# A change to a kernel

A Trainium2 kernel in Tile. Each change is traced through the code before it is run; then its result is given, and at the end why.

## The inputs

From the reference program:

~~~python
D_MODEL = 2048
BATCH = 1
SEQ = 256
DEPTH = 1
GRID_W = 64
D_ATTN = D_MODEL // 2
HEAD_DIM = 128
N_ATTN_HEADS = D_ATTN // HEAD_DIM
WIN_R = 8
WIN_C = 16
D_REC = D_MODEL - D_ATTN
REC_BLOCKS = 8
REC_BLOCK_W = D_REC // REC_BLOCKS
CONV_W = 4
C_RG = 8.0
D_IN_PROJ = 3 * D_ATTN + 2 * D_REC
D_FF = -(-8 * D_MODEL // (3 * 256)) * 256
D_PLE = 256
EPS = 1e-6
NEG_INF = -1e9
kernel_name = "hymba_natten_rglru_sandwich_encoder"
_drawn_inputs = setup_inputs
def setup_inputs(seed: int = 0) -> dict:
    key = jax.random.key(seed)
    ks = jax.random.split(key, 32)
    f32 = jnp.float32
    def nrm(k, shape, scale):
        return jax.random.normal(k, shape, f32) * scale
    def gain(k, n):
        return 1.0 + 0.02 * jax.random.normal(k, (DEPTH, n), f32)
    u = jax.random.uniform(ks[10], (DEPTH, 2, D_REC), f32, minval=0.9, maxval=0.999)
    a0 = u ** (1.0 / C_RG)
    lam = jnp.log(a0) - jnp.log1p(-a0)
    return {
        "x": nrm(ks[0], (BATCH, SEQ, D_MODEL), 1.0),
        "p": nrm(ks[1], (DEPTH, BATCH, SEQ, D_PLE), 1.0),
        "g_mix_pre": gain(ks[2], D_MODEL),
        "w_in": nrm(ks[3], (DEPTH, D_MODEL, D_IN_PROJ), D_MODEL ** -0.5),
        "rpb": nrm(ks[4], (DEPTH, N_ATTN_HEADS, 2 * WIN_R - 1, 2 * WIN_C - 1), 0.02),
        "conv_w": nrm(ks[5], (DEPTH, CONV_W, D_REC), CONV_W ** -0.5),
        "conv_b": nrm(ks[6], (DEPTH, D_REC), 0.01),
        "w_rg_a": nrm(ks[7], (DEPTH, 2, REC_BLOCKS, REC_BLOCK_W, REC_BLOCK_W), REC_BLOCK_W ** -0.5),
        "b_rg_a": nrm(ks[8], (DEPTH, 2, D_REC), 0.01),
        "w_rg_i": nrm(ks[9], (DEPTH, 2, REC_BLOCKS, REC_BLOCK_W, REC_BLOCK_W), REC_BLOCK_W ** -0.5),
        "b_rg_i": nrm(ks[11], (DEPTH, 2, D_REC), 0.01),
        "lam": lam,
        "g_attn_out": gain(ks[12], D_ATTN),
        "g_rec_out": gain(ks[13], D_REC),
        "w_out": nrm(ks[14], (DEPTH, D_ATTN + D_REC, D_MODEL), (D_ATTN + D_REC) ** -0.5),
        "g_mix_post": gain(ks[15], D_MODEL),
        "g_ffn_pre": gain(ks[16], D_MODEL),
        "w_ffn_gate": nrm(ks[17], (DEPTH, D_MODEL, D_FF), D_MODEL ** -0.5),
        "w_ffn_up": nrm(ks[18], (DEPTH, D_MODEL, D_FF), D_MODEL ** -0.5),
        "w_ffn_down": nrm(ks[19], (DEPTH, D_FF, D_MODEL), D_FF ** -0.5),
        "g_ffn_post": gain(ks[20], D_MODEL),
        "g_ple_pre": gain(ks[21], D_MODEL),
        "w_ple_gate": nrm(ks[22], (DEPTH, D_MODEL, D_MODEL), D_MODEL ** -0.5),
        "w_ple_proj": nrm(ks[23], (DEPTH, D_PLE, D_MODEL), D_PLE ** -0.5),
        "g_ple_post": gain(ks[24], D_MODEL),
    }
def setup_inputs(seed=0):
    import zlib
    import numpy as np
    out = dict(_drawn_inputs(seed))
    spreads = {}
    factors = {'rpb': 5.932,
     'b_rg_a': 31.33,
     'b_rg_i': 8.0,
     'g_attn_out': 17.079,
     'g_rec_out': 16.081,
     'g_mix_post': 3.761,
     'g_ffn_pre': 3.951,
     'g_ffn_post': 19.011,
     'g_ple_pre': 32.015,
     'g_ple_post': 25.097}
    for name, (base, spread) in spreads.items():
        noise = np.random.default_rng([zlib.crc32(name.encode()), seed]).standard_normal(out[name].shape)
        drawn = base * np.exp(spread * noise) if base else spread * noise
        out[name] = __import__('jax').numpy.asarray(drawn.astype(out[name].dtype))
    for name, factor in factors.items():
        out[name] = (out[name] * factor).astype(out[name].dtype)
    return out
~~~

## The kernel

This version passes the check below. Parts that the changes do not touch are left out, as marked.

~~~python
from contextlib import ExitStack
import numpy as np
import concourse.bass as bass
import concourse.tile as tile
from concourse import mybir
from concourse._compat import with_exitstack
from concourse.masks import make_identity
F32 = mybir.dt.float32
F32R = mybir.dt.float32r
AF = mybir.ActivationFunctionType
ALU = mybir.AluOpType
AX = mybir.AxisListType
P = 128
S = 256
NT = S // P
D = 2048
KD = D // P
DA = 1024
H = 8
DR = 1024
NB = 8
DFF = 5632
DP = 256
N = 512
# ... lines 25 to 30 left out
SCALE = 128 ** -0.5
# ... lines 32 to 39 left out
    VEC_COLS[_n] = (_at, _w)
    _at += _w
NVEC = _at
# ... lines 43 to 56 stand in the diff
        self.free = {k: [0.0] * n for k, n in slots.items()}
# ... lines 58 to 69 stand in the diff
            except StopIteration:
                self.tasks.remove(task)
# ... lines 72 to 77 stand in the diff
        if isinstance(task.op, Event):
# ... lines 79 to 84 stand in the diff
        s = max(self.clk[eng], task.ready)
        if take:
            if not self.free[take]:
                return None
            s = max(s, min(self.free[take]))
        if tables and self.tables not in tables:
            s += self.TABLE
        return s
    def _best(self, idle):
        best = None
        for task in list(self.tasks):
# ... lines 96 to 107 stand in the diff
            self.free[take].remove(min(self.free[take]))
        if tables and self.tables not in tables:
# ... lines 110 to 123 stand in the diff
        while event.t is None:
            b = self._best(True)
            assert b is not None, [(t.gen.__name__, t.op) for t in self.tasks]
            self._run(*b)
        return event.t
    def main(self, cost, *after):
        t = max([self.clk["pe"]] + [self.reach(e) for e in after])
        self.clk["pe"] = max(t, self.clk["pe"]) + cost
COPY = None
EXP, SIG, SQRT, GELU, SILU = ("e",), ("s",), ("q",), ("g",), ("u",)
TANH = ("e", "s")
def act(n, tables=COPY, take=None, give=None):
    return ("act", 0.15 + 0.00082 * n, tables, take, give)
def dve(n, take=None, give=None):
    return ("dve", 0.08 + 0.00104 * n, None, take, give)
def pe(cost, take=None, give=None):
    return ("pe", cost, None, take, give)
def dma(kb, take=None):
    return ("dma", kb / 340.0, None, take, None)
@with_exitstack
def layer(ctx: ExitStack, tc: tile.TileContext, a: dict, out: bass.AP):
    nc = tc.nc
    const = ctx.enter_context(tc.tile_pool(name="const", bufs=1))
    wp = ctx.enter_context(tc.tile_pool(name="wp", bufs=W_BUFS))
    at = ctx.enter_context(tc.tile_pool(name="at", bufs=1))
    ps = ctx.enter_context(tc.tile_pool(name="ps", bufs=4, space=bass.MemoryType.PSUM))
    plan = Plan(wr=R_BUFS, w=W_BUFS, sm=SM_BUFS, ev=1, mid=2, bt=2)
# ... lines 151 to 153 left out
        return ps.tile([P, 2, S], F32, tag="sm", name=name, bufs=SM_BUFS)
    def raw_tile():
        return wp.tile([P, 2, N], F32, tag="wr", name="wr", bufs=R_BUFS)
# ... lines 157 to 162 left out
    eps = const.tile([P, 1], F32, name="eps")
    nc.gpsimd.memset(eps, EPS)
    def col(name, i):
        c = VEC_COLS[name][0] + i
        return vec[:, c : c + 1]
# ... lines 168 to 170 left out
    def split(hi, lo, src, n, give=None):
        yield act(n)
        nc.scalar.copy(hi, src)
        yield dve(n, give=give)
        nc.vector.tensor_tensor(out=lo, in0=src, in1=f32(hi), op=ALU.subtract)
    def gained_split(hi, lo, src, g, give=None):
        yield act(S)
        nc.scalar.activation(hi, src, AF.Copy, scale=g)
        yield dve(S, give=give)
# ... lines 180 to 183 left out
        yield pe(0.44, take="sm")
        tr = bank("tr")
# ... lines 186 to 191 left out
    def mm3(o, lh, ll, rh, rl, start, stop):
        nc.tensor.matmul(o, lh, rh, start=start, stop=False)
        nc.tensor.matmul(o, lh, rl, start=False, stop=False)
        nc.tensor.matmul(o, ll, rh, start=False, stop=stop)
    def rstd_of(ss, n, dst, tmp):
        yield act(ss.shape[-1], SQRT)
        nc.scalar.activation(tmp, ss, AF.Sqrt, bias=eps, scale=1.0 / n)
        yield dve(ss.shape[-1])
        nc.vector.reciprocal(dst, tmp)
    def done(event):
        event.t = plan.now
    def hT_pair(n):
        return (
            at.tile([P, KD, S], F32R, tag="hT_hi", name=f"{n}_hi"),
            at.tile([P, KD, S], F32R, tag="hT_lo", name=f"{n}_lo"),
        )
    def big(i, n, dt=F32R):
        return at.tile([P, 8, S], dt, tag=f"big{i}", name=n)
    class Act:
        def __init__(self, pairs):
            self.at = {}
            self.ev = [Event() for _ in range(pairs)]
        def blocks(self, hi, lo, base, n, first=0):
            for i in range(n):
                self.at[base + i] = (hi[:, first + i, :], lo[:, first + i, :])
    class Chunk:
        def __init__(self, post, before=None):
            self.post, self.before, self.accs, self.free = post, before, None, Event()
    tiles = []
    segs = []
    def seg(chunk, w, n0, lhs, ks, first=True, last=True, after=None):
        s = (chunk, lhs, ks, first, last, after, len(tiles))
        for k, _ in ks:
            tiles.append((w, k, n0))
        segs.append(s)
    raws, his, los = {}, {}, {}
    ev_raw, ev_hi, ev_lo = {}, {}, {}
    extra_loads = {}
    big_w = {}
    def load_stream():
        for i, (w, k, n0) in enumerate(tiles):
# ... lines 233 to 235 left out
            yield dma(512, take="wr")
            raws[i] = raw_tile()
            nc.sync.dma_start(
# ... lines 239 to 246 stand in the diff
                yield act(2 * N)
                his[i], los[i] = big_w[i][0](), big_w[i][1]()
            else:
                yield act(2 * N, take="w")
                his[i] = wp.tile([P, 2, N], F32R, tag="wh", name="wh")
                los[i] = wp.tile([P, 2, N], F32R, tag="wl", name="wl")
            nc.scalar.copy(his[i], raws[i])
# ... lines 254 to 259 stand in the diff
                out=los[i], in0=raws.pop(i), in1=f32(his[i]), op=ALU.subtract
# ... lines 261 to 269 stand in the diff
                st, sp = start and j == 0, stop and j == 1
# ... lines 271 to 276 stand in the diff
            plan.reach(opened[-2].free)
        opened.append(chunk)
        chunk.accs = [ps.tile([P, N], F32, tag="acc", name=f"acc{t}") for t in range(NT)]
    def run_seg(s):
        chunk, lhs, ks, first, last, after, i0 = s
        if after:
            after()
        if first:
# ... lines 285 to 298 stand in the diff
            plan.add(chunk.post(chunk), plan.clk["pe"] + plan.SEM)
            plan.run()
# ... lines 301 to 314 stand in the diff
                xs[k], a["xT"][2 * k * P : (2 * k + 2) * P, :].rearrange("(k p) s -> p k s", p=P)
# ... lines 316 to 332 stand in the diff
                yield from gained_split(
                    hT_hi[:, b, :], hT_lo[:, b, :], xs[k][:, j, :], col("g_mix_pre", b)
                )
            done(hT.ev[k])
# ... lines 337 to 348 stand in the diff
    ev_c8 = Event()
    def decay():
        lam = cols("lam")
        la = [const.tile([P, 16], F32, name=f"la{i}") for i in range(4)]
# ... lines 353 to 385 left out
        yield dve(16)
        nc.vector.tensor_scalar(out=c8, in0=c8, scalar1=C_RG, scalar2=None, op0=ALU.mult)
        done(ev_c8)
# ... lines 389 to 398 stand in the diff
        nc.gpsimd.memset(xp[:, :, 0:2], 0.0)
        nc.gpsimd.memset(xp[:, :, S + 2 : S + 4], 0.0)
        t1["xp"] = xp
        for n in ("xc",):
            t1[n] = p1.tile([P, 2, S], F32, name=n)
        for n in ("xch", "xcl"):
            t1[n] = p1.tile([P, 2, S], F32R, name=n)
        for n in ("r", "ig", "av", "th"):
            t1[n] = p1.tile([P, 2, 2, S], F32, name=n)
        for n in ("gh", "gl"):
            t1[n] = p1.tile([P, 8, P], F32R, name=n)
        for n in ("qh", "ql", "kh", "kl"):
            t1[n] = p1.tile([P, HB, S], F32R, name=n)
# ... lines 412 to 428 stand in the diff
        for t in range(NT):
            yield act(N, tables, take="ev" if t == 0 else None)
            if e is None:
# ... lines 432 to 435 left out
    ev_rec = [Event() for _ in range(5)]
    def xr_post(hf):
        def post(ch):
            e = yield from evac(ch, AF.Copy, COPY)
            if hf:
                yield ev_rec[hf]
            xp = t1["xp"]
            for b in range(0, HB, 2):
                tr = yield from transposed(e, b)
                if b == 2:
                    plan.free["ev"].append(plan.now)
                yield act(2 * S, give="sm")
                nc.scalar.copy(xp[:, b : b + 2, 2 : S + 2], tr)
            for u in range(2):
                yield from rec_unit(hf * HB + 2 * u, xp[:, 2 * u : 2 * u + 2, :])
            done(ev_rec[hf + 1])
        return post
    def load_gates(b0, raw, here):
        yield dma(512)
        for z in range(2):
            for i, wn in enumerate(("w_rg_a", "w_rg_i")):
                nc.sync.dma_start(
# ... lines 458 to 468 stand in the diff
        for b in range(2):
            for j in range(4):
                w = col("conv_w", j * 8 + b0 + b)
# ... lines 472 to 477 left out
                else:
                    nc.vector.scalar_tensor_tensor(
                        out=xc[:, b, :], in0=xp[:, b, j : j + S], scalar=w, in1=xc[:, b, :],
                        op0=ALU.mult, op1=ALU.add,
# ... lines 482 to 488 stand in the diff
                yield pe(0.66, take="sm")
                pg[z] = bank("pg")
                for c in range(2):
# ... lines 492 to 494 left out
            for z in range(2):
                for c in range(2):
                    yield act(S, SIG, give="sm" if c else None)
# ... lines 498 to 503 stand in the diff
                for c in range(2):
                    w = z * 8 + b0 + c
                    yield act(S, tab)
# ... lines 507 to 543 stand in the diff
        nc.tensor.matmul(pb[:, 0, :], ones, ss, start=True, stop=True)
        rb = const.tile([P, S], F32, name=f"rb_{name}")
        yield act(S, SQRT, give="sm")
        nc.scalar.activation(rb, pb[:, 0, :], AF.Sqrt, bias=eps, scale=1.0 / DA)
# ... lines 548 to 559 stand in the diff
                    plan.free["ev"].append(plan.now)
# ... lines 561 to 611 stand in the diff
    def load_biases():
        for h in range(H):
            yield dma(256, take="bt")
# ... lines 615 to 625 stand in the diff
                sl = slice(t * P, (t + 1) * P)
# ... lines 627 to 633 stand in the diff
            nc.vector.tensor_reduce(
                out=st[:, 0, :], in_=pr, op=ALU.max, axis=AX.X, negate=True
            )
            for t in range(NT):
                yield act(S, EXP)
                nc.scalar.activation(
                    pr[:, t, :], pr[:, t, :], AF.Exp, bias=st[:, 0, t : t + 1],
                    accum_out=st[:, 1, t : t + 1],
# ... lines 642 to 644 left out
            for t in range(NT):
                yield dve(S // 2)
                nc.vector.tensor_scalar(
# ... lines 648 to 658 stand in the diff
            if g:
                yield ev_att[0]
            for t in range(NT):
                r = rstd_x[:, t : t + 1]
                yield act(N)
                nc.scalar.activation(vh[:, t, :], ch.accs[t], AF.Copy, scale=r)
            for t in range(NT):
                r = rstd_x[:, t : t + 1]
                yield dve(N)
                nc.vector.scalar_tensor_tensor(
                    out=vl[:, t, :], in0=ch.accs[t], scalar=r, in1=f32(vh[:, t, :]),
# ... lines 670 to 689 stand in the diff
            nc.vector.tensor_scalar(
                out=attnT[:, h, :], in0=po[:, 0, :], scalar1=col("g_attn_out", h), scalar2=None,
                op0=ALU.mult,
            )
            yield act(S, give="sm")
# ... lines 695 to 714 stand in the diff
                out=attnT[:, sl, :], in0=attnT[:, sl, :],
                in1=ra[:, None, :].to_broadcast([P, 2, S]), op=ALU.mult,
            )
            yield from split(at_hi[:, sl, :], at_lo[:, sl, :], attnT[:, sl, :], 2 * S)
            done(mixT.ev[b // 2])
    O_Q, O_K, O_V, O_X, O_G = 0, DA, 2 * DA, 3 * DA, 3 * DA + DR
    KS = [(k, k) for k in range(0, KD, 2)]
# ... lines 722 to 734 stand in the diff
            plan.reach(e)
        p1_ctx.close()
        rs = ctx.enter_context(tc.tile_pool(name="rs", bufs=1))
        t2["pool"] = rs
        for n in ("h", "mg", "ple"):
            t2[n] = rs.tile([P, NT, D], F32, name=n)
        t2["pTh"] = rs.tile([P, 2, S], F32R, name="pTh")
# ... lines 742 to 746 left out
    ev_gain = {}
    def load_gain(n):
        yield dma(1024)
        g = t2["pool"].tile([P, D], F32, tag="gain", name=f"gain_{n}")
        nc.sync.dma_start(g, a[n].to_broadcast([P, D]))
        t2["gain"] = g
    def load_p2():
# ... lines 754 to 764 stand in the diff
    class Sub:
        def __init__(self, name, gain, gname):
            self.name, self.gname = name, gname
            self.ss = const.tile([P, NT, 4], F32, name=f"ss_{name}")
            self.chunks = [Event() for _ in range(4)]
            ev_gain[name] = Event()
            self.gain = gain
# ... lines 772 to 778 stand in the diff
                    yield dve(N)
                    nc.vector.tensor_tensor(out=mg[:, t, sl], in0=src, in1=mg[:, t, sl], op=ALU.add)
                    src = mg[:, t, sl]
                yield act(N)
                junk = rs.tile([P, N], F32, tag="junk", name="junk", bufs=2)
# ... lines 784 to 794 stand in the diff
    def next_norm(sub, nxt, rstd, ev_rstd, g_next):
        for e in sub.chunks:
            yield e
# ... lines 798 to 800 left out
        tot, rt, ro = small(f"tot_{n}"), small(f"rt_{n}"), small(f"ro_{n}")
        yield dve(64)
        nc.vector.tensor_reduce(out=tot, in_=sub.ss, op=ALU.add, axis=AX.X)
        yield from rstd_of(tot, D, ro, rt)
        yield ev_h
# ... lines 806 to 812 stand in the diff
                nc.vector.scalar_tensor_tensor(
                    out=h[:, t, sl], in0=mg[:, t, sl], scalar=ro[:, t : t + 1], in1=h[:, t, sl],
# ... lines 815 to 821 stand in the diff
                yield act(N)
                junk = t2["pool"].tile([P, N], F32, tag="junk", name="junk", bufs=2)
                nc.scalar.activation(junk, h[:, t, sl], AF.Square, accum_out=ssh[:, t, c : c + 1])
        tot, rt = small(f"toth_{n}"), small(f"rth_{n}")
# ... lines 826 to 833 left out
        sl = slice(c * N, (c + 1) * N)
# ... lines 835 to 852 left out
    mix = Sub("mix", "g_mix_post", "g_ffn_pre")
    hF = Act(KD // 2)
    rstd_f, ev_rf = small("rstd_f"), Event()
    def sub_post(sub, c, add=False, after=None):
        def post(ch):
            yield from sub.chunk(c, ch, add)
            if c == 3:
                plan.add(after(), plan.now)
        return post
    def after_mix():
# ... lines 863 to 875 stand in the diff
    hP = Act(KD // 2)
    rstd_p, ev_rp = small("rstd_p"), Event()
    es = {}
    def gate_post(f):
        def post(ch):
# ... lines 881 to 912 left out
        def __init__(self, name):
            super().__init__(KD // 2)
            self.name, self.halves = name, {}
# ... lines 916 to 939 left out
    for part, (f0, f1) in enumerate(parts):
# ... lines 941 to 945 left out
        for c in range(4):
            last = part == len(parts) - 1
            post = sub_post(ffn, c, True, after_ffn) if last else down_post(part, c)
            seg(Chunk(post), "w_ffn_down", c * N, mid,
                [(f0 * 4 + k, k) for k in range(0, (f1 - f0) * 4, 2)])
# ... lines 951 to 962 stand in the diff
        junk = rs.tile([P, N], F32, tag="junk", name="junk", bufs=2)
        nc.scalar.activation(junk, e, AF.Square, accum_out=ple.ss[:, t, c : c + 1])
        yield dve(N)
        nc.vector.tensor_tensor(out=t2["mg"][:, t, sl], in0=e, in1=t2["gain"][:, sl], op=ALU.mult)
    def gated_post(c):
        def post(ch):
            yield ev_rp
            yield ev_gain["ple"]
            for t in range(NT):
                yield from ple_piece(c, ch, t)
            done(ch.free)
# ... lines 974 to 984 stand in the diff
            yield dve(N)
            nc.vector.scalar_tensor_tensor(
                out=h[:, t, sl], in0=mg[:, t, sl], scalar=ro, in1=h[:, t, sl],
# ... lines 988 to 991 left out
    last = Chunk(None)
    for c in range(3):
        seg(Chunk(gated_post(c)), "w_ple_gate", c * N, hP, KS)
    seg(last, "w_ple_gate", 3 * N, hP, KS)
# ... lines 996 to 1001 stand in the diff
            i = 2 * (n // 2) + part
            if i not in bw:
                bw[i] = big(i, f"bw{i}").rearrange("p (w k m) s -> p w k (m s)", w=2, k=2)
            return bw[i][:, n % 2, :, :]
        return f
    ev_big = Event()
# ... lines 1008 to 1016 stand in the diff
        for n, s in enumerate(segs[:-1]):
            run_seg(s)
            if n == len(segs) - 5:
                ev_big.t = plan.clk["pe"]
        chunk, lhs, ks, _, _, _, i0 = segs[-1]
        open_chunk(chunk)
# ... lines 1023 to 1031 stand in the diff
            plan.reach(e)
    assert not plan.tasks, [t.op for t in plan.tasks]
def kernel(**inputs):
# ... lines 1035 to 1072 left out
~~~

## The check

Each version is built for the chip and then run in the instruction-level simulator with its race detector on. The run must end, and the outputs must be finite and agree with the reference within bounds. A version can fail by a data race, a semaphore race, a deadlock, NaN or inf, wrong values, a read of memory that it has not written, or a refusal by the build. The simulator fills memory that was never written with NaN and refuses most reads of bytes that still belong to an earlier tile. Tile gives a tile its slot at its first write; tiles of one tag take their slots in the order in which the code first writes them, while other ready work may be reordered; a deadlock over slots is found when the kernel is built. The race detector takes semaphore waits and drains, with what follows from them, as order. Queue order serves between TensorE's matmuls and transposes, except in the row-tile case below; on another engine it does not order a compute instruction's write after an earlier compute instruction's read, whatever the distance. It also counts as data races, when nothing orders them, two engines on one PSUM bank and 32-partition quadrant, reads included; two matmuls from different row tiles of one tiling mode into one bank and quadrant; and two Pool instructions in which different Q7 cores both read or both write the same 16 partitions, the cores being counted from each operand's start partition. A wait on an engine's compute instruction covers its earlier compute instructions. Most reads of SBUF or PSUM bytes last written under another tensor's name are refused, padding included.

## Change 1, to the kernel above

~~~diff
--- before.py
+++ after.py
@@ -43,14 +43,16 @@
 W_BUFS = 4
 R_BUFS = 4
 SM_BUFS = 4
+LATE = 0.8
 class Event:
     t = None
 class Task:
-    def __init__(self, gen, ready):
-        self.gen, self.ready, self.op = gen, ready, None
+    def __init__(self, gen, ready, late):
+        self.gen, self.ready, self.sure, self.late, self.op = gen, ready, ready, late, None
 class Plan:
     SEM = 0.15
     TABLE = 1.3
+    LATENCY = 2.0
     MARGIN = 0.4
     def __init__(self, **slots):
         self.clk = {"act": 0.0, "dve": 0.0, "pe": 0.0, "dma": 0.0}
@@ -58,12 +60,12 @@
         self.tables = None
         self.tasks = []
         self.now = 0.0
-    def add(self, gen, ready=0.0):
-        t = Task(gen, ready)
+    def add(self, gen, ready=0.0, late=0.0):
+        t = Task(gen, ready, late)
         self.tasks.append(t)
         self._next(t)
-    def _next(self, task):
-        self.now = task.ready
+    def _next(self, task, now=None):
+        self.now = task.ready if now is None else now
         while True:
             try:
                 task.op = next(task.gen)
@@ -72,6 +74,7 @@
                 return
             if isinstance(task.op, Event) and task.op.t is not None:
                 task.ready = self.now = max(task.ready, task.op.t)
+                task.sure = max(task.sure, task.op.t)
                 continue
             return
     def _start(self, task):
@@ -79,6 +82,7 @@
             if task.op.t is None:
                 return None
             task.ready = max(task.ready, task.op.t)
+            task.sure = max(task.sure, task.op.t)
             self._next(task)
             return self._start(task) if task in self.tasks else None
         eng, _, tables, take, _ = task.op
@@ -96,12 +100,16 @@
             s = self._start(task)
             if s is None:
                 continue
-            if task.op[0] == "pe" and not idle and s + self.MARGIN > self.clk["pe"] + 1e-9:
-                if max(task.ready, 0.0) + self.MARGIN > self.clk["pe"]:
+            if not idle:
+                if task.op[0] == "pe":
+                    if task.sure + self.MARGIN > self.clk["pe"] or s > self.clk["pe"]:
+                        continue
+                elif s >= self.clk["pe"]:
                     continue
-            if best is None or s < best[0] - 0.05:
-                best = (s, task)
-        return best
+            late = task.late() if callable(task.late) else task.late
+            if best is None or s + late < best[0] - 0.05:
+                best = (s + late, s, task)
+        return best and best[1:]
     def _run(self, s, task):
         eng, cost, tables, take, give = task.op
         if take:
@@ -110,14 +118,17 @@
             self.tables = tables[0]
         end = s + cost
         self.clk[eng] = end
-        task.ready = end + (2.0 if eng == "dma" else self.SEM)
+        task.ready = s if eng == "dma" else end + self.SEM
+        task.sure = end - self.MARGIN if eng == "pe" else task.ready
+        if eng == "pe" and not give:
+            task.ready = end
         if give:
             self.free[give].append(task.ready)
-        self._next(task)
+        self._next(task, end + self.LATENCY if eng == "dma" else None)
     def run(self):
         while True:
             b = self._best(False)
-            if b is None or b[0] >= self.clk["pe"]:
+            if b is None:
                 return
             self._run(*b)
     def reach(self, event):
@@ -239,8 +250,12 @@
                 raws[i], a[w][k * P : (k + 2) * P, n0 : n0 + N].rearrange("(k p) n -> p k n", p=P)
             )
             done(ev_raw[i])
+    at_hi, at_lo, at_pe = [0], [0], [0]
+    def lateness(at):
+        return LATE if at[0] - at_pe[0] >= 2 else -LATE
     def hi_stream():
         for i in range(len(tiles)):
+            at_hi[0] = i
             yield ev_raw[i]
             if i in big_w:
                 yield big_w[i][2]
@@ -254,6 +269,7 @@
             done(ev_hi[i])
     def lo_stream():
         for i in range(len(tiles)):
+            at_lo[0] = i
             yield ev_hi[i]
             yield dve(2 * N, give="wr")
             nc.vector.tensor_tensor(
@@ -261,9 +277,10 @@
             )
             done(ev_lo[i])
     MM = 0.216
-    def products(i, kx, lhs, accs, ts, start, stop):
-        wh, wl = his[i], los[i]
+    def products(i, kx, lhs, accs, ts, start, stop, *after):
         for j in range(2):
+            plan.main(6 * MM * len(ts) / NT, ev_lo[i], lhs.ev[kx // 2], *after)
+            wh, wl = his[i], los[i]
             hi, lo = lhs.at[kx + j]
             for t in ts:
                 sl = slice(t * P, (t + 1) * P)
@@ -271,6 +288,14 @@
                 nc.tensor.matmul(accs[t], hi[:, sl], wh[:, j, :], start=st, stop=False)
                 nc.tensor.matmul(accs[t], hi[:, sl], wl[:, j, :], start=False, stop=False)
                 nc.tensor.matmul(accs[t], lo[:, sl], wh[:, j, :], start=False, stop=sp)
+            at_pe[0] = max(at_pe[0], i)
+            if j:
+                free_w(i)
+            plan.run()
+    def free_w(i):
+        if i not in keep:
+            plan.free["w"].append(plan.clk["pe"])
+    keep = set()
     opened = []
     def open_chunk(chunk):
         if len(opened) >= 2:
@@ -285,14 +310,10 @@
             open_chunk(chunk)
         for n, (_, kx) in enumerate(ks):
             i = i0 + n
-            before = [ev_lo[i], lhs.ev[kx // 2]]
-            if first and n == 0 and len(opened) > 2:
-                before.append(opened[-3].free)
-            plan.main(12 * MM, *before)
-            products(i, kx, lhs, chunk.accs, range(NT), first and n == 0, last and n == len(ks) - 1)
-            plan.free["w"].append(plan.clk["pe"])
+            before = [opened[-3].free] if first and n == 0 and len(opened) > 2 else []
+            products(i, kx, lhs, chunk.accs, range(NT), first and n == 0,
+                     last and n == len(ks) - 1, *before)
             his.pop(i), los.pop(i)
-            plan.run()
         if last:
             if chunk.before:
                 chunk.before()
@@ -301,14 +322,11 @@
     hT = Act(KD // 2)
     hT_hi, hT_lo = hT_pair("hT0")
     hT.blocks(hT_hi, hT_lo, 0, KD)
-    sp_ctx = ExitStack()
-    sp = sp_ctx.enter_context(tc.tile_pool(name="sp", bufs=1))
-    xs, ev_xs = [], [Event() for _ in range(KD // 2)]
-    xn, ev_xn = [], [Event() for _ in range(NT)]
-    for k in range(KD // 2):
-        xs.append(sp.tile([P, 2, S], F32, name=f"xs{k}"))
-    for t in range(NT):
-        xn.append(sp.tile([P, D], F32, name=f"xn{t}"))
+    xs_half = [big(i, f"xs{i}", F32) for i in range(2)]
+    xs = [xs_half[k // 4][:, 2 * (k % 4) : 2 * (k % 4) + 2, :] for k in range(KD // 2)]
+    ev_xs = [Event() for _ in range(KD // 2)]
+    xn = [big(2 + t, f"xn{t}", F32).rearrange("p k s -> p (k s)") for t in range(NT)]
+    ev_xn = [Event() for _ in range(2 * NT)]
     def load_xs(k):
         def f():
             nc.sync.dma_start(
@@ -316,17 +334,18 @@
             )
             done(ev_xs[k])
         return (256, f)
-    def load_xn(t):
+    def load_xn(i):
         def f():
-            nc.sync.dma_start(xn[t], a["x"][t * P : (t + 1) * P, :])
-            done(ev_xn[t])
-        return (1024, f)
+            t, c = i // 2, slice(i % 2 * DA, (i % 2 + 1) * DA)
+            nc.sync.dma_start(xn[t][:, c], a["x"][t * P : (t + 1) * P, c])
+            done(ev_xn[i])
+        return (512, f)
     for k in range(KD // 2):
         extra_loads.setdefault(k, []).append(load_xs(k))
-    for t in range(NT):
-        extra_loads.setdefault(8 + t, []).append(load_xn(t))
-    def make_hT():
-        for k in range(KD // 2):
+    for i in range(2 * NT):
+        extra_loads.setdefault(8 + i, []).append(load_xn(i))
+    def make_hT(odd):
+        for k in range(odd, KD // 2, 2):
             yield ev_xs[k]
             for j in range(2):
                 b = 2 * k + j
@@ -337,12 +356,17 @@
     rstd_x = const.tile([P, NT], F32, name="rstd_x")
     ev_x = Event()
     def norm_x():
-        ss = const.tile([P, NT], F32, name="ss_x")
-        for t in range(NT):
-            yield ev_xn[t]
-            yield act(D)
-            nc.scalar.activation(xn[t], xn[t], AF.Square, accum_out=ss[:, t : t + 1])
-        yield from rstd_of(ss, D, rstd_x, const.tile([P, NT], F32, name="rt_x"))
+        ss = const.tile([P, NT, 2], F32, name="ss_x")
+        for i in range(2 * NT):
+            t, c = i // 2, i % 2
+            v = xn[t][:, c * DA : (c + 1) * DA]
+            yield ev_xn[i]
+            yield act(DA)
+            nc.scalar.activation(v, v, AF.Square, accum_out=ss[:, t, c : c + 1])
+        tot = const.tile([P, NT], F32, name="tot_x")
+        yield dve(64)
+        nc.vector.tensor_reduce(out=tot, in_=ss, op=ALU.add, axis=AX.X)
+        yield from rstd_of(tot, D, rstd_x, const.tile([P, NT], F32, name="rt_x"))
         done(ev_x)
     c8 = const.tile([P, 16], F32, name="c8")
     nc8 = const.tile([P, 16], F32, name="nc8")
@@ -389,10 +413,7 @@
     t1 = {}
     p1_ctx = ExitStack()
     def open_p1():
-        plan.reach(ev_x)
-        for e in hT.ev:
-            plan.reach(e)
-        sp_ctx.close()
+        t1["hs"], t1["rec_hi"] = big(0, "hs", F32), big(1, "rec_hi")
         p1 = p1_ctx.enter_context(tc.tile_pool(name="p1", bufs=1))
         t1["pool"] = p1
         xp = p1.tile([P, HB, S + 4], F32, name="xp")
@@ -412,17 +433,20 @@
         for n in ("vh", "vl"):
             t1[n] = p1.tile([P, NT, N], F32R, name=n)
         for n in ("ph", "pl"):
-            t1[n] = p1.tile([P, HB, NT, S], F32R, name=n)
-        t1["pr"] = p1.tile([P, NT, S], F32, name="pr")
-        t1["st"] = p1.tile([P, 3, NT], F32, name="st")
+            t1[n] = p1.tile([P, 2, NT, S], F32R, name=n)
+        for n in range(2):
+            t1["pr", n] = p1.tile([P, NT, S], F32, name=f"pr{n}")
+            t1["st", n] = p1.tile([P, 3, NT], F32, name=f"st{n}")
+        for n in ("sqr", "sqa"):
+            t1[n] = p1.tile([P, 2, S], F32, name=n)
     HB = 4
-    hs = big(0, "hs", F32)
-    rec_hi, rec_lo = big(1, "rec_hi"), big(2, "rec_lo")
-    attnT = big(3, "attnT", F32)
+    mixT = Act(KD // 2)
     ssr = const.tile([P, S], F32, name="ssr")
     ssa = const.tile([P, S], F32, name="ssa")
-    mixT = Act(KD // 2)
-    mixT.blocks(rec_hi, rec_lo, 8, NB)
+    def second_tiles():
+        plan.reach(ev_x)
+        t1["rec_lo"], t1["attnT"] = big(2, "rec_lo"), big(3, "attnT", F32)
+        mixT.blocks(t1["rec_hi"], t1["rec_lo"], 8, NB)
     def evac(ch, func, tables):
         yield ev_x
         e = None
@@ -458,11 +482,16 @@
                     raw[:, 4 * z + 2 * i : 4 * z + 2 * i + 2, :],
                     a[wn][z, b0 : b0 + 2].rearrange("n c d -> c n d"),
                 )
+        there = Event()
+        done(there)
+        yield there
+        yield from split(t1["gh"], t1["gl"], raw, 2 * N)
         done(here)
     def rec_unit(b0, xp):
         xc, xch, xcl = t1["xc"], t1["xch"], t1["xcl"]
         r, ig, av, th = t1["r"], t1["ig"], t1["av"], t1["th"]
         gh, gl = t1["gh"], t1["gl"]
+        hs = t1["hs"]
         raw = av.rearrange("p z c (m d) -> p (z c m) d", d=P)
         here = Event()
         plan.add(load_gates(b0, raw, here), plan.now)
@@ -482,7 +511,7 @@
                     )
         yield from split(xch, xcl, xc, 2 * S)
         yield here
-        yield from split(gh, gl, raw, 2 * N)
+        gated = [Event() for _ in range(2)]
         for i, (dst, bn) in enumerate(((r, "b_rg_a"), (ig, "b_rg_i"))):
             pg = [None] * 2
             for z in range(2):
@@ -498,6 +527,8 @@
                     nc.scalar.activation(
                         dst[:, z, c, :], pg[z][:, c, :], AF.Sigmoid, bias=col(bn, z * 8 + b0 + c)
                     )
+                if i:
+                    plan.add(gate_input(z, gated[z]), plan.now)
         yield ev_c8
         for dst, func, tab, sc in ((th, AF.Tanh, TANH, c8), (av, AF.Exp, EXP, nc8)):
             for z in range(2):
@@ -507,37 +538,47 @@
                     nc.scalar.activation(
                         dst[:, z, c, :], r[:, z, c, :], func, scale=sc[:, w : w + 1]
                     )
-        yield dve(4 * S)
-        nc.vector.tensor_tensor(
-            out=ig, in0=ig, in1=xc[:, None, :, :].to_broadcast([P, 2, 2, S]), op=ALU.mult
-        )
-        yield act(4 * S)
-        nc.scalar.activation(r, av, AF.Square)
-        yield dve(4 * S)
-        nc.vector.scalar_tensor_tensor(
-            out=r, in0=r, scalar=1.0, in1=th, op0=ALU.add, op1=ALU.mult
-        )
-        yield act(4 * S, SQRT)
-        nc.scalar.activation(r, r, AF.Sqrt)
-        yield dve(4 * S)
-        nc.vector.tensor_tensor(out=ig, in0=ig, in1=r, op=ALU.mult)
+        both = [Event() for _ in range(2)]
         for z in range(2):
-            for c in range(2):
-                yield dve(S)
-                if z == 0:
-                    nc.vector.tensor_tensor_scan(
-                        hs[:, b0 + c, :], av[:, z, c, :], ig[:, z, c, :], 0.0,
-                        op0=ALU.mult, op1=ALU.add,
-                    )
-                else:
-                    nc.vector.tensor_tensor_scan(
-                        th[:, z, c, ::-1], av[:, z, c, ::-1], ig[:, z, c, ::-1], 0.0,
-                        op0=ALU.mult, op1=ALU.add,
-                    )
+            plan.add(scans(z, b0, gated[z], both), plan.now)
+        for e in both:
+            yield e
         yield dve(2 * S)
         nc.vector.tensor_tensor(
             out=hs[:, b0 : b0 + 2, :], in0=hs[:, b0 : b0 + 2, :], in1=th[:, 1, :, :], op=ALU.add
         )
+    def gate_input(z, gated):
+        yield dve(2 * S)
+        nc.vector.tensor_tensor(
+            out=t1["ig"][:, z, :, :], in0=t1["ig"][:, z, :, :], in1=t1["xc"], op=ALU.mult
+        )
+        done(gated)
+    def scans(z, b0, gated, both):
+        r, ig, av, th = (t1[n][:, z, :, :] for n in ("r", "ig", "av", "th"))
+        hs = t1["hs"]
+        yield act(2 * S)
+        nc.scalar.activation(r, av, AF.Square)
+        yield dve(2 * S)
+        nc.vector.scalar_tensor_tensor(
+            out=r, in0=r, scalar=1.0, in1=th, op0=ALU.add, op1=ALU.mult
+        )
+        yield act(2 * S, SQRT)
+        nc.scalar.activation(r, r, AF.Sqrt)
+        yield gated
+        yield dve(2 * S)
+        nc.vector.tensor_tensor(out=ig, in0=ig, in1=r, op=ALU.mult)
+        for c in range(2):
+            yield dve(S)
+            if z == 0:
+                nc.vector.tensor_tensor_scan(
+                    hs[:, b0 + c, :], av[:, c, :], ig[:, c, :], 0.0, op0=ALU.mult, op1=ALU.add
+                )
+            else:
+                nc.vector.tensor_tensor_scan(
+                    th[:, c, ::-1], av[:, c, ::-1], ig[:, c, ::-1], 0.0,
+                    op0=ALU.mult, op1=ALU.add,
+                )
+        done(both[z])
     def group_rstd(ss, name):
         yield pe(0.44, take="sm")
         pb = bank(f"pb_{name}")
@@ -548,12 +589,22 @@
         yield dve(S)
         nc.vector.reciprocal(rb, rb)
         return rb
+    def add_squares(ss, sq, first):
+        yield dve(S)
+        if first:
+            nc.vector.tensor_tensor(out=ss, in0=sq[:, 0, :], in1=sq[:, 1, :], op=ALU.add)
+            return
+        nc.vector.tensor_tensor(out=ss, in0=ss, in1=sq[:, 0, :], op=ALU.add)
+        yield dve(S)
+        nc.vector.tensor_tensor(out=ss, in0=ss, in1=sq[:, 1, :], op=ALU.add)
     def yg_post(hf):
         def post(ch):
             b0 = hf * HB
             e = yield from evac(ch, AF.Gelu_apprx_tanh, GELU)
             yield ev_rec[hf + 1]
-            yield ev_rec[hf + 2]
+            hs, sq = t1["hs"], t1["sqr"]
+            if hf:
+                yield ev_rec[3]
             for b in range(0, HB, 2):
                 tr = yield from transposed(e, b)
                 if b == 2:
@@ -561,51 +612,46 @@
                 h2 = hs[:, b0 + b : b0 + b + 2, :]
                 yield dve(2 * S, give="sm")
                 nc.vector.tensor_tensor(out=h2, in0=tr, in1=h2, op=ALU.mult)
-            sq = t1["th"].rearrange("p z c s -> p (z c) s")
-            yield act(HB * S)
-            nc.scalar.activation(sq, hs[:, b0 : b0 + HB, :], AF.Square)
-            yield dve(2 * S)
-            nc.vector.tensor_tensor(out=sq[:, 0:2, :], in0=sq[:, 0:2, :], in1=sq[:, 2:4, :], op=ALU.add)
-            if hf:
-                yield dve(S)
-                nc.vector.tensor_tensor(out=ssr, in0=ssr, in1=sq[:, 0, :], op=ALU.add)
-                yield dve(S)
-                nc.vector.tensor_tensor(out=ssr, in0=ssr, in1=sq[:, 1, :], op=ALU.add)
-            else:
-                yield dve(S)
-                nc.vector.tensor_tensor(out=ssr, in0=sq[:, 0, :], in1=sq[:, 1, :], op=ALU.add)
+                yield act(2 * S)
+                nc.scalar.activation(sq, h2, AF.Square)
+                yield from add_squares(ssr, sq, b0 + b == 0)
             done(ev_rec[hf + 3])
             if not hf:
                 return
             rb = yield from group_rstd(ssr, "rec")
-            for b in range(0, NB, 2):
-                for c in range(2):
-                    yield dve(S)
-                    nc.vector.scalar_tensor_tensor(
-                        out=hs[:, b + c, :], in0=hs[:, b + c, :], scalar=col("g_rec_out", b + c),
-                        in1=rb, op0=ALU.mult, op1=ALU.mult,
-                    )
-                sl = slice(b, b + 2)
-                yield from split(rec_hi[:, sl, :], rec_lo[:, sl, :], hs[:, sl, :], 2 * S)
-                done(mixT.ev[4 + b // 2])
+            for odd in range(2):
+                plan.add(rec_norm(odd, rb), plan.now)
         return post
-    ev_k = [Event() for _ in range(2)]
-    ev_heads = [Event() for _ in range(2)]
+    def rec_norm(odd, rb):
+        hs, rec_hi, rec_lo = t1["hs"], t1["rec_hi"], t1["rec_lo"]
+        for b in range(2 * odd, NB, 4):
+            for c in range(2):
+                yield dve(S)
+                nc.vector.scalar_tensor_tensor(
+                    out=hs[:, b + c, :], in0=hs[:, b + c, :], scalar=col("g_rec_out", b + c),
+                    in1=rb, op0=ALU.mult, op1=ALU.mult,
+                )
+            sl = slice(b, b + 2)
+            yield from split(rec_hi[:, sl, :], rec_lo[:, sl, :], hs[:, sl, :], 2 * S)
+            done(mixT.ev[4 + b // 2])
+    ev_v = [Event() for _ in range(2)]
     ev_att = [Event() for _ in range(2)]
     def qk_post(g, which):
         def post(ch):
             hi, lo = t1[which + "h"], t1[which + "l"]
             e = yield from evac(ch, AF.Copy, COPY)
             if g:
-                yield ev_heads[0]
+                yield ev_p[HB - 2]
+                yield ev_p[HB - 1]
             for b in range(0, HB, 2):
                 tr = yield from transposed(e, b)
                 if b == 2:
                     plan.free["ev"].append(plan.now)
                 yield from split(hi[:, b : b + 2, :], lo[:, b : b + 2, :], tr, 2 * S, give="sm")
             if which == "k":
-                done(ev_k[g])
-                plan.add(heads(g), plan.now)
+                for lane in range(2):
+                    plan.add(heads(g, lane), plan.now)
+                plan.add(attend(g), plan.now)
         return post
     bts = {}
     ev_bt = [Event() for _ in range(H)]
@@ -615,11 +661,14 @@
             bts[h] = t1["pool"].tile([P, NT, S], F32, tag="bt", name="bt", bufs=2)
             nc.sync.dma_start(bts[h], a["bias"][h].rearrange("(t q) k -> q t k", q=P))
             done(ev_bt[h])
-    def heads(g):
+    ev_p = [Event() for _ in range(H)]
+    ev_pv = [Event() for _ in range(H // 2)]
+    def heads(g, lane):
         qh, ql, kh, kl = (t1[n] for n in ("qh", "ql", "kh", "kl"))
-        pr, st = t1["pr"], t1["st"]
-        for b in range(HB):
-            yield ev_bt[g * HB + b]
+        pr, st = t1["pr", lane], t1["st", lane]
+        for b in range(lane, HB, 2):
+            h = g * HB + b
+            yield ev_bt[h]
             yield pe(0.66, take="sm")
             sc = bank("sc")
             for t in range(NT):
@@ -627,7 +676,7 @@
                 mm3(sc[:, t, :], qh[:, b, sl], ql[:, b, sl], kh[:, b, :], kl[:, b, :], True, True)
             yield dve(2 * S, give="sm")
             nc.vector.scalar_tensor_tensor(
-                out=pr, in0=sc, scalar=SCALE, in1=bts[g * HB + b], op0=ALU.mult, op1=ALU.add
+                out=pr, in0=sc, scalar=SCALE, in1=bts[h], op0=ALU.mult, op1=ALU.add
             )
             plan.free["bt"].append(plan.now)
             yield dve(2 * S)
@@ -648,11 +697,13 @@
                     out=pr[:, t, :], in0=pr[:, t, :], scalar1=st[:, 2, t : t + 1], scalar2=None,
                     op0=ALU.mult,
                 )
-            if g and b == 0:
-                yield ev_att[0]
             tr = yield from transposed(pr, 0)
-            yield from split(t1["ph"][:, b, :, :], t1["pl"][:, b, :, :], tr, 2 * S, give="sm")
-        done(ev_heads[g])
+            if h >= 2:
+                yield ev_pv[h // 2 - 1]
+            yield from split(
+                t1["ph"][:, lane, :, :], t1["pl"][:, lane, :, :], tr, 2 * S, give="sm"
+            )
+            done(ev_p[h])
     def v_post(g):
         def post(ch):
             vh, vl = t1["vh"], t1["vl"]
@@ -670,20 +721,23 @@
                     op0=ALU.mult, op1=ALU.subtract,
                 )
             done(ch.free)
-            yield ev_heads[g]
-            yield from attend(g)
+            done(ev_v[g])
         return post
     def attend(g):
-        ph, pl, vh, vl, sq = (t1[n] for n in ("ph", "pl", "vh", "vl", "pr"))
+        ph, pl, vh, vl, sq, attnT = (t1[n] for n in ("ph", "pl", "vh", "vl", "sqa", "attnT"))
+        yield ev_v[g]
         for b in range(0, HB, 2):
+            h = g * HB + b
+            yield ev_p[h]
+            yield ev_p[h + 1]
             yield pe(1.32, take="sm")
             po = bank("po")
             for c in range(2):
                 sl = slice((b + c) * P, (b + c + 1) * P)
                 for t in range(NT):
-                    mm3(po[:, c, :], vh[:, t, sl], vl[:, t, sl], ph[:, b + c, t, :],
-                        pl[:, b + c, t, :], t == 0, t == NT - 1)
-            h = g * HB + b
+                    mm3(po[:, c, :], vh[:, t, sl], vl[:, t, sl], ph[:, c, t, :],
+                        pl[:, c, t, :], t == 0, t == NT - 1)
+            done(ev_pv[h // 2])
             yield act(2 * S)
             nc.scalar.activation(sq, po, AF.Square)
             yield dve(S)
@@ -695,20 +749,18 @@
             nc.scalar.activation(
                 attnT[:, h + 1, :], po[:, 1, :], AF.Copy, scale=col("g_attn_out", h + 1)
             )
-            yield dve(S)
-            if h:
-                nc.vector.tensor_tensor(out=ssa, in0=ssa, in1=sq[:, 0, :], op=ALU.add)
-                yield dve(S)
-                nc.vector.tensor_tensor(out=ssa, in0=ssa, in1=sq[:, 1, :], op=ALU.add)
-            else:
-                nc.vector.tensor_tensor(out=ssa, in0=sq[:, 0, :], in1=sq[:, 1, :], op=ALU.add)
+            yield from add_squares(ssa, sq, h == 0)
         done(ev_att[g])
         if not g:
             return
         ra = yield from group_rstd(ssa, "attn")
         at_hi, at_lo = hT_pair("attn")
         mixT.blocks(at_hi, at_lo, 0, H)
-        for b in range(0, H, 2):
+        for odd in range(2):
+            plan.add(attn_norm(odd, ra, at_hi, at_lo), plan.now)
+    def attn_norm(odd, ra, at_hi, at_lo):
+        attnT = t1["attnT"]
+        for b in range(2 * odd, H, 4):
             sl = slice(b, b + 2)
             yield dve(2 * S)
             nc.vector.tensor_tensor(
@@ -722,13 +774,12 @@
     def start_biases():
         plan.add(load_biases(), plan.clk["pe"])
     for n, (n0, post) in enumerate((
-        (O_X, xr_post(0)), (O_Q, qk_post(0, "q")), (O_K, qk_post(0, "k")),
-        (O_X + N, xr_post(1)), (O_V, v_post(0)), (O_G, yg_post(0)),
-        (O_Q + N, qk_post(1, "q")), (O_K + N, qk_post(1, "k")),
-        (O_G + N, yg_post(1)), (O_V + N, v_post(1)),
+        (O_X, xr_post(0)), (O_V, v_post(0)), (O_Q, qk_post(0, "q")), (O_K, qk_post(0, "k")),
+        (O_X + N, xr_post(1)), (O_V + N, v_post(1)), (O_Q + N, qk_post(1, "q")),
+        (O_K + N, qk_post(1, "k")), (O_G, yg_post(0)), (O_G + N, yg_post(1)),
     )):
-        seg(Chunk(post, None if n else open_p1), "w_in", n0, hT, KS,
-            after=start_biases if n == 2 else None)
+        seg(Chunk(post, (open_p1, second_tiles)[n] if n < 2 else None), "w_in", n0, hT, KS,
+            after=start_biases if n == 3 else None)
     t2 = {}
     def open_p2():
         for e in mixT.ev:
@@ -754,11 +805,14 @@
         yield from load_gain("g_mix_post")
         done(ev_gain["mix"])
         yield dma(256)
+        here = Event()
         nc.sync.dma_start(t2["pw"], a["pT"].rearrange("(k p) s -> p k s", p=P))
+        done(here)
         for t in range(NT):
             yield dma(1024)
             nc.sync.dma_start(t2["h"][:, t, :], a["x"][t * P : (t + 1) * P, :])
         done(ev_h)
+        yield here
         yield from split(t2["pTh"], t2["pTl"], t2["pw"], 2 * S)
         pT.blocks(t2["pTh"], t2["pTl"], 0, 2)
         done(pT.ev[0])
@@ -772,7 +826,10 @@
         def chunk(self, c, ch, add=False):
             sl = slice(c * N, (c + 1) * N)
             mg, rs = t2["mg"], t2["pool"]
-            yield ev_gain[self.name]
+            early = ev_gain[self.name].t is None
+            if add and early:
+                yield ev_gain[self.name]
+                early = False
             for t in range(NT):
                 src = ch.accs[t]
                 if add:
@@ -784,11 +841,22 @@
                 nc.scalar.activation(
                     junk, src, AF.Square, accum_out=self.ss[:, t, c : c + 1]
                 )
-                yield dve(N)
-                nc.vector.tensor_tensor(
-                    out=mg[:, t, sl], in0=src, in1=t2["gain"][:, sl], op=ALU.mult
-                )
+                if early:
+                    yield act(N)
+                    nc.scalar.copy(mg[:, t, sl], src)
+                else:
+                    yield dve(N)
+                    nc.vector.tensor_tensor(
+                        out=mg[:, t, sl], in0=src, in1=t2["gain"][:, sl], op=ALU.mult
+                    )
             done(ch.free)
+            if early:
+                yield ev_gain[self.name]
+                for t in range(NT):
+                    yield dve(N)
+                    nc.vector.tensor_tensor(
+                        out=mg[:, t, sl], in0=mg[:, t, sl], in1=t2["gain"][:, sl], op=ALU.mult
+                    )
             done(self.chunks[c])
     def small(n, w=NT):
         return const.tile([P, w], F32, name=n)
@@ -806,7 +874,10 @@
         h, mg = t2["h"], t2["mg"]
         hi, lo = hT_pair(f"hT_{n}")
         nxt.blocks(hi, lo, 0, KD)
+        ssh = const.tile([P, NT, 4], F32, name=f"ssh_{n}")
         for c in range(4):
+            if c > 1:
+                yield nxt.ev[2 * c - 4]
             sl = slice(c * N, (c + 1) * N)
             for t in range(NT):
                 yield dve(N)
@@ -815,7 +886,7 @@
                     op0=ALU.mult, op1=ALU.add,
                 )
             plan.add(transpose_h(c, hi, lo, nxt, sub.gname), plan.now)
-        ssh = const.tile([P, NT, 4], F32, name=f"ssh_{n}")
+        yield nxt.ev[6]
         for c in range(4):
             sl = slice(c * N, (c + 1) * N)
             for t in range(NT):
@@ -863,13 +934,15 @@
         return next_norm(mix, hF, rstd_f, ev_rf, ("ffn", "g_ffn_post"))
     R_KS = [(k, k) for k in range(8, KD, 2)]
     A_KS = [(k, k) for k in range(0, 8, 2)]
-    ch = [Chunk(sub_post(mix, c, after=after_mix)) for c in range(4)]
+    ch = [
+        Chunk(sub_post(mix, c, after=after_mix), None if c else open_p2) for c in range(4)
+    ]
     for c in range(2):
-        seg(ch[c], "w_out", c * N, mixT, R_KS, last=False)
+        seg(ch[c], "w_out", c * N, mixT, A_KS, last=False)
     for c in range(2):
-        seg(ch[c], "w_out", c * N, mixT, A_KS, first=False, after=None if c else open_p2)
+        seg(ch[c], "w_out", c * N, mixT, R_KS, first=False)
     for c in range(2, 4):
-        seg(ch[c], "w_out", c * N, mixT, R_KS + A_KS)
+        seg(ch[c], "w_out", c * N, mixT, A_KS + R_KS)
     embedding(0)
     embedding(1)
     ffn = Sub("ffn", "g_ffn_post", "g_ple_pre")
@@ -951,12 +1024,18 @@
     embedding(2)
     embedding(3)
     ple = Sub("ple", "g_ple_post", None)
-    def ple_piece(c, ch, t):
+    def preload(func, tables):
+        yield act(1, tables)
+        nc.scalar.activation(scratch, eps, func)
+    scratch = small("scratch", 1)
+    def ple_piece(c, ch, t, then=None):
         sl = slice(c * N, (c + 1) * N)
         rs = t2["pool"]
         yield act(N, SIG)
         e = rs.tile([P, N], F32, tag="sg", name="sg", bufs=2)
         nc.scalar.activation(e, ch.accs[t], AF.Sigmoid, scale=rstd_p[:, t : t + 1])
+        if then:
+            plan.add(preload(AF.Sqrt, then), plan.now)
         yield dve(N)
         nc.vector.tensor_tensor(out=e, in0=e, in1=t2["ple"][:, t, sl], op=ALU.mult)
         yield act(N)
@@ -974,11 +1053,13 @@
         return post
     ends = [Event() for _ in range(NT)]
     def finish(t, ch):
-        yield from ple_piece(3, ch, t)
+        yield from ple_piece(3, ch, t, SQRT)
         tot, rt, ro = small(f"tote{t}", 1), small(f"rte{t}", 1), small(f"roe{t}", 1)
         yield dve(16)
         nc.vector.tensor_reduce(out=tot, in_=ple.ss[:, t, :], op=ALU.add, axis=AX.X)
         yield from rstd_of(tot, D, ro, rt)
+        if t == 0:
+            yield from preload(AF.Sigmoid, SIG)
         h, mg = t2["h"], t2["mg"]
         for c in range(4):
             sl = slice(c * N, (c + 1) * N)
@@ -996,6 +1077,7 @@
     for i in range(len(tiles)):
         ev_raw[i], ev_hi[i], ev_lo[i] = Event(), Event(), Event()
     i0 = segs[-1][-1]
+    keep.update(range(i0, i0 + 8))
     bw = {}
     def big_part(n, part):
         def f():
@@ -1008,9 +1090,10 @@
     for n in range(4):
         big_w[i0 + n] = (big_part(n, 0), big_part(n, 1), ev_big)
     plan.add(load_stream())
-    plan.add(hi_stream())
-    plan.add(lo_stream())
-    plan.add(make_hT())
+    plan.add(hi_stream(), late=lambda: lateness(at_hi))
+    plan.add(lo_stream(), late=lambda: lateness(at_lo))
+    plan.add(make_hT(0))
+    plan.add(make_hT(1))
     plan.add(norm_x())
     plan.add(decay())
     with tc.manual_schedule():
@@ -1023,9 +1106,7 @@
         for t in range(NT):
             order = list(range(8)) if t == 0 else [4, 5, 6, 7, 0, 1, 2, 3]
             for n, m in enumerate(order):
-                plan.main(6 * MM, ev_lo[i0 + m], lhs.ev[m], opened[-3].free)
-                products(i0 + m, ks[m][1], lhs, chunk.accs, [t], n == 0, n == 7)
-                plan.run()
+                products(i0 + m, ks[m][1], lhs, chunk.accs, [t], n == 0, n == 7, opened[-3].free)
             plan.add(finish(t, chunk), plan.clk["pe"] + plan.SEM)
             plan.run()
         for e in ends:
~~~

### Trace

1. The hunks in order:
   - `Task`, `Plan`: new `sure`, `late`, `LATENCY`; different issue times and choices, no memory.
   - Streams and `products`: `plan.main` per half tile, `free_w`, `keep`.
   - Inputs: `xs`, `xn` move from pool `sp` to tags `big0`..`big3`; `xn` loads are halved; `ss_x` becomes `[P, NT, 2]`.
   - `open_p1`, `second_tiles`: `hs`, `rec_hi`, then `rec_lo`, `attnT` made on the same tags; `ph`/`pl` shrink to two lanes; `pr`, `st` double; `sqr`, `sqa` are new.
   - Recurrence: gate split moves into `load_gates`; `gate_input`, `scans` are tasks per direction; `rec_norm` runs in two tasks.
   - Attention: `heads(g, lane)`, `attend(g)` and `attn_norm` become tasks, with `ev_p`, `ev_pv`, `ev_v`.
   - The `w_in` segments change order: V+N is sixth; G and G+N are last.
   - `open_p2` becomes `before` of the first `w_out` chunk; `Sub.chunk` gains an early path; `next_norm` waits on `nxt.ev`; the `w_out` halves swap.
   - End: `preload` writes `scratch`; `make_hT` is split in two.

2. Does `Plan` keep an event from being used before its writer is emitted? `_next(task, end + LATENCY)` sets `now` for a DMA, so `done(ev_raw[i])` gets the landing time. `task.ready = s` would start the same generator's next engine operation early, but `load_gates` does `done(there)` then `yield there`, and `load_p2` uses `here`. Even a wrong plan time alters only emission order and which path `Sub.chunk` takes; Tile's semaphores follow the real accesses. This closes.

3. Weights: `products` calls `plan.main(..., ev_lo[i], ...)` before `wh, wl = his[i], los[i]`, so both entries exist. For j=1 the events already have times. `free_w(i)` runs once at j=1 for ordinary tiles. The last eight are in `keep`, so their two visits (t=0 and t=1) add no false slots. `his.pop` stays in `run_seg` alone. This closes.

4. Tags `big0`, `big1`: `xs` is read by `gained_split`. `open_p1` runs as `before` of chunk 0, after its eight tiles reached `lhs.ev[0..7]`, so every read of `xs` is already emitted. `hs` is first written later, in `scans`, and `rec_hi` later still. Tags `big2`, `big3`: `second_tiles` starts with `plan.reach(ev_x)`, after the `Square` over all four pieces of `xn`. Both handovers close.

5. Recurrence. Could `scans` read `ig` before the gating? `yield gated` precedes `ig * r`, and `gate_input(z)` is added after both columns' sigmoids for z. Could the next unit's DMA into `av` precede its readers? `rec_unit` ends after both `both` events, which follow the scans reading `av`. `gh`, `gl` are rewritten only after the previous unit's gate matmuls were emitted. Reverse scan z=1 writes `th[:, c, ::-1]` after `r` consumed `th`. `yg_post(0)` now squares into `sqr`, not `th`, so dropping the wait on `ev_rec[2]` leaves no shared scratch.

6. Lanes. First trip h=0,1: no `ev_pv` wait. Middle h=2,3: each holds an `sm` bank from `transposed`, then waits on `ev_pv[0]`. `attend(0)` needs one bank of `SM_BUFS = 4`; the other two can be held by `pg` or a transposition, which return them unaided. Last h=6,7 wait on `ev_pv[2]`. `qk_post(1)` waits on `ev_p[2]` and `ev_p[3]`, which follow h=0,1 in their lanes. No cycle of events appears.

7. Now the tag shared with attention's output: `hT_pair` uses `tag="hT_hi"` and `tag="hT_lo"` in pool `at`, opened with `bufs=1`. The first tenant is `hT0`, the stationary operand of all ten `w_in` chunks. The second is `hT_pair("attn")`, taken in `attend(1)` and first written by the `split` in `attn_norm`. What puts that write after the last read of `hT0`?

8. In the old order V+N was the tenth chunk, and `attend(1)` ran inside `v_post(1)`, whose generator is added after that chunk's products. That placed every read of `hT0` earlier in the code. Now `attend(1)` is added by `qk_post(1, "k")`, the post of the eighth chunk. Its waits are `ev_v[1]` (sixth chunk) and `ev_p[4..7]`. Then come `group_rstd(ssa, "attn")`, `hT_pair("attn")` and `attn_norm`. None names chunk 9 or 10, and nothing reaches their end. `plan.free` has no entry for `hT`, so the planner does not hold it either.

9. Can the plan emit that split before the tenth chunk ends? Two chunks remain: 8 tiles × 2 × 6 × 0.216 = 20.7 µs each, 41.5 µs at least. The chain after the K+N products:
   - evacuation and two transposes with splits, about 7 µs;
   - two rounds of heads per lane, each about 6 to 9 µs including waits for a PE place, so 12 to 18 µs;
   - last `attend` pair, about 4 µs;
   - `group_rstd` with a table load, about 4 µs.

   The sum is 27 to 33 µs, short of 41.5. Competition comes from the weight streams (0.99 µs ScalarE and 1.14 µs VectorE per 2.59 µs tile) and `yg_post(0)`. If the streams stall the PE, the remaining window grows. These are estimates; left-out lines and the greedy choices prevent an exact timetable.

10. Consequence where it comes first: ScalarE's `nc.scalar.copy(hi, src)` to the attention tile needs the slot of `hT0`, released only after the last `w_in` matmuls. Those need `wh` tiles copied by ScalarE in `hi_stream`, emitted behind that copy under `tc.manual_schedule()`. The Trainium skill's PSUM page calls the ScalarE queue strict FIFO, so later copies cannot pass. That is a slot cycle, which the build finds.

11. The rest, briefly. `open_p2` reaches all `mixT.ev` before `p1_ctx.close()`, and the first mix post is added after it. In `Sub.chunk`, the early path writes `mg` by ScalarE, frees the banks, and multiplies after `ev_gain`; a non-early pass finds `t2["gain"]` emitted. In `next_norm`, c=2 waits on `ev[0]`, c=3 on `ev[2]`, then `ev[6]`; the body of `transpose_h` is left out. `preload` reads the written `eps`; `scratch` is only written. Pool p1: `ph` and `pl` give back 8 KiB, `pr`, `sqr`, `sqa` take 6 KiB, so it shrinks.

12. The one open place is the `hT` handover in steps 7 to 10. It is not certain on every timetable, but the estimated chain is shorter than the two remaining chunks and no line orders it. No value or memory fault was found elsewhere. The expected first failure is a deadlock over the `hT_hi`/`hT_lo` slots at build; if the planner happens to issue `attn_norm` after the tenth chunk, the version passes.

Verdict before the run: it deadlocks (chance of passing: 42 in 100).

### Result

The version deadlocked.

~~~text
DeadlockException: Deadlock detected!
Tile wr_2366 (needed by I-2367, InstDMACopy from kernel.py::249) is waiting for a slot of tag 'wr' (without tag= or offset=, a tile's tag is its name) of pool 'wp' (bufs=4); all of that tag's slots are held by wr_2234, wr_2254, wr_2270, wr_2309.
Tile attn_hi_2320 (needed by I-2333, InstTensorCopy from kernel.py::184) is waiting for a slot of tag 'hT_hi' of pool 'at' (bufs=1); all of that tag's slots are held by hT0_hi_78.
If the tiles on a line above must be live at the same time, raise bufs= for their tag or give some of them another tag.
  line 1150, in kernel: with tile.TileContext(nc) as tc:
~~~

## Trying a fix

Steps 7 to 10 found this fault. The message names the copy at line 184 as I-2333, which writes `attn_hi_2320` while `hT0_hi_78` holds the one `hT_hi` slot. Weight load I-2367 waits with all four `wr` slots held. The repair must end the tenth `w_in` chunk before the attention pair is written.

~~~diff
--- before.py
+++ after.py
@@ -637,4 +637,5 @@
     ev_v = [Event() for _ in range(2)]
     ev_att = [Event() for _ in range(2)]
+    ev_hT_read = Event()
     def qk_post(g, which):
         def post(ch):
@@ -755,4 +756,5 @@
             return
         ra = yield from group_rstd(ssa, "attn")
+        yield ev_hT_read
         at_hi, at_lo = hT_pair("attn")
         mixT.blocks(at_hi, at_lo, 0, H)
@@ -772,4 +774,7 @@
     O_Q, O_K, O_V, O_X, O_G = 0, DA, 2 * DA, 3 * DA, 3 * DA + DR
     KS = [(k, k) for k in range(0, KD, 2)]
+    def hT_read():
+        ev_hT_read.t = plan.clk["pe"] + plan.SEM
+    w_in_before = {0: open_p1, 1: second_tiles, 9: hT_read}
     def start_biases():
         plan.add(load_biases(), plan.clk["pe"])
@@ -779,5 +784,5 @@
         (O_K + N, qk_post(1, "k")), (O_G, yg_post(0)), (O_G + N, yg_post(1)),
     )):
-        seg(Chunk(post, (open_p1, second_tiles)[n] if n < 2 else None), "w_in", n0, hT, KS,
+        seg(Chunk(post, w_in_before.get(n)), "w_in", n0, hT, KS,
             after=start_biases if n == 3 else None)
     t2 = {}
~~~

`run_seg` calls `before` after the tenth chunk's products are emitted, so every read of `hT0` precedes the first write of the attention pair. `attend(1)` waits after `group_rstd` has returned its `sm` bank, and no remaining `w_in` chunk needs `mixT.ev`, so the wait closes no cycle. It adds no memory. The remaining risk is a second fault that the deadlock hid, in the later pool handover or the left-out lines; that seems small. Chance of passing: 86 in 100.

The patched version passed the check.

The run confirms that waiting for the end of the tenth `w_in` chunk is enough for the check; the patched version was not run on a chip. The patch cures the fault by adding the missing order. It gives up any overlap of `attn_norm` with the remaining `w_in` chunks, while `group_rstd` stays ahead of the wait. The wait could also stand in `attn_norm` before `split`, leaving the first `attnT` multiplication free.

## Why change 1 failed

The rule is that, under `tc.manual_schedule()`, a first write under a tag with `bufs=1` must be emitted after the last read of the tile that holds the slot, when later work on the writing engine feeds those reads. Here it applies to the pair that `hT_pair` makes in pool `at`. Before the change, `attend(1)` ran inside `v_post(1)`, the post of the tenth chunk, and this place in the code protected the handover.

On a chip. The build stops while the instructions are being ordered, so no program exists and nothing reaches a chip.

The trace in hindsight. The forecast of a deadlock was right. Steps 7 and 8 decided it: one slot per tag, and no wait of `attend(1)` on the last two chunks. Step 10 gave the cycle; the message confirms its `hT_hi` end and adds the stalled `wr` load.

Step 12 left open the case that the planner issues `attn_norm` after the tenth chunk. The failing version did not do so; the patched version forces that order and passes. Step 9's sum of 27 to 33 µs was an estimate that rested partly on left-out lines. The result settles on which side of the handover the write fell, but does not confirm the figures. Step 12's "No value or memory fault was found elsewhere" fits the patched version, which passes with this wait added.

To carry over. When a change can move a task's first write of a tile earlier, check whether the slot that it needs is still held. If, under `tc.manual_schedule()`, later work on the writing engine feeds the holder's remaining reads, let the place in the code or a wait put that first write after the last of those reads, or raise `bufs=` for the tag, or give the tile another tag.
